# A change to a kernel

A Trainium2 kernel in raw Bass. Each change is traced through the code before it is run; then its result is given, and at the end why.

## The inputs

From the reference program:

~~~python
D_MODEL = 2048
BATCH = 1
SEQ = 256
DEPTH = 2
N_MIXERS = 2
HEAD_DIM = 64
N_HEADS = D_MODEL // HEAD_DIM
SWA_KV_HEADS = 8
SWA_GROUP = N_HEADS // SWA_KV_HEADS
WINDOW = 128
BLOCK = 128
ROPE_THETA = 500000.0
ROT_DIM = HEAD_DIM // 4
D_FF = int(math.ceil((8 * D_MODEL / 3) / 256) * 256)
N_SWA = (DEPTH + 1) // 2
N_FOX = DEPTH // 2
RMS_EPS = 1e-6
kernel_name = "hybrid_swa_sink_fox_swiglu_sandwich"
_drawn_inputs = setup_inputs
def setup_inputs(seed: int = 0) -> dict:
    key = jax.random.key(seed)
    ks = jax.random.split(key, 10)
    f32 = jnp.float32
    x = jax.random.normal(ks[0], (BATCH, SEQ, D_MODEL), f32)
    positions = jnp.broadcast_to(jnp.arange(SEQ, dtype=jnp.int32), (BATCH, SEQ)).astype(jnp.int32)
    norm_gains = 1.0 + 0.05 * jax.random.normal(ks[1], (DEPTH, 4, D_MODEL), f32)
    swa_in_dim = (N_HEADS + 2 * SWA_KV_HEADS) * HEAD_DIM
    swa_w_in = jax.random.normal(ks[2], (N_SWA, D_MODEL, swa_in_dim), f32) * D_MODEL ** -0.5
    swa_sinks = 0.5 * jax.random.normal(ks[3], (N_SWA, N_HEADS), f32)
    swa_w_out = jax.random.normal(ks[4], (N_SWA, N_HEADS * HEAD_DIM, D_MODEL), f32) * (N_HEADS * HEAD_DIM) ** -0.5
    fox_in_dim = 3 * N_HEADS * HEAD_DIM + N_HEADS
    fox_w_in = jax.random.normal(ks[5], (N_FOX, D_MODEL, fox_in_dim), f32) * D_MODEL ** -0.5
    fox_b_f = 2.0 + 0.5 * jax.random.normal(ks[6], (N_FOX, N_HEADS), f32)
    fox_w_out = jax.random.normal(ks[7], (N_FOX, N_HEADS * HEAD_DIM, D_MODEL), f32) * (N_HEADS * HEAD_DIM) ** -0.5
    ffn_w_gate_up = jax.random.normal(ks[8], (DEPTH, D_MODEL, 2 * D_FF), f32) * D_MODEL ** -0.5
    ffn_w_down = jax.random.normal(ks[9], (DEPTH, D_FF, D_MODEL), f32) * D_FF ** -0.5
    return {"x": x, "positions": positions, "norm_gains": norm_gains,
            "swa_w_in": swa_w_in, "swa_sinks": swa_sinks, "swa_w_out": swa_w_out,
            "fox_w_in": fox_w_in, "fox_b_f": fox_b_f, "fox_w_out": fox_w_out,
            "ffn_w_gate_up": ffn_w_gate_up, "ffn_w_down": ffn_w_down}
def setup_inputs(seed=0):
    import zlib
    import numpy as np
    out = dict(_drawn_inputs(seed))
    spreads = {}
    factors = {}
    for name, (base, spread) in spreads.items():
        noise = np.random.default_rng([zlib.crc32(name.encode()), seed]).standard_normal(out[name].shape)
        drawn = base * np.exp(spread * noise) if base else spread * noise
        out[name] = __import__('jax').numpy.asarray(drawn.astype(out[name].dtype))
    for name, factor in factors.items():
        out[name] = (out[name] * factor).astype(out[name].dtype)
    return out
~~~

## The kernel

This version passes the check below. Parts that the changes do not touch are left out, as marked.

~~~python
from contextlib import ExitStack
import concourse.bass as bass
import numpy as np
from concourse import mybir
from concourse.alu_op_type import AluOpType as ALU
F32 = mybir.dt.float32
F32R = mybir.dt.float32r
I32 = mybir.dt.int32
ACT = mybir.ActivationFunctionType
AX = mybir.AxisListType
P = 128
D = 2048
SEQ = 256
NT = SEQ // P
KT = D // P
CH = 512
NC_D = D // CH
DH = 64
NH = D // DH
GH = CH // DH
NG = NH // GH
# ... lines 22 to 25 left out
HALF = ROT // 2
# ... lines 27 to 31 left out
UT = 16
STEPS = NT * UT
RING = 24
STAGE = 8
PAIR = 2
NSTAGE = STAGE // PAIR
LOOP_UNITS = 3
LT = LOOP_UNITS * UT
SWA_UNITS = 2 + NG
FOX_UNITS = 3 * NG
U_SWA = 0
U_SWA_OUT = U_SWA + SWA_UNITS
U_FFN = [U_SWA_OUT + NC_D, 0]
U_FOX = U_FFN[0] + 3 * FG
# ... lines 46 to 53 stand in the diff
X_STEPS = (8, 11, 14, 18)
X_REST_STEPS = (10, 13, 16, 20)
# ... lines 56 to 62 stand in the diff
    if not last:
        return s // UT, s % UT
    if s < 24:
        return s // 12, s % 12
    return (s - 24) // 4, 12 + s % 4
def transposes_in_order():
    number = {}
    def use(*key):
        number[key] = len(number)
# ... lines 72 to 93 stand in the diff
TR = transposes_in_order()
TR_LOOP = TR[("qk", U_FOX + 6, 0)] - TR[("qk", U_FOX + 3, 0)]
def build(nc, x, positions, norm_gains, swa_w_in, swa_sinks, swa_w_out,
          fox_w_in, fox_b_f, fox_w_out, ffn_w_gate_up, ffn_w_down, out):
    with ExitStack() as ctx:
        def sb(name, shape, dt=F32):
            return ctx.enter_context(nc.sbuf_tensor(name, shape, dt))
        def sem(name):
            return ctx.enter_context(nc.semaphore(name))
        ring_hi = sb("ring_hi", [P, RING, CH], F32R)
        ring_lo = sb("ring_lo", [P, RING, CH], F32R)
        stage = sb("stage", [P, STAGE, CH])
        x_sb = sb("x_sb", [P, NT, D])
        a_hi = sb("a_hi", [P, KT, SEQ], F32R)
        a_lo = sb("a_lo", [P, KT, SEQ], F32R)
        ident = sb("ident", [P, P])
        mask = sb("mask", [P, 3, P])
# ... lines 111 to 114 left out
        sinks_p = sb("sinks_p", [P, NH])
        b_f = sb("b_f", [P, NH])
        ones = sb("ones", [P, 1])
        inv_freq = sb("inv_freq", [P, HALF])
        half_pow = sb("half_pow", [P, 1])
        pos_i = sb("pos_i", [P, NT], I32)
        pos_f = sb("pos_f", [P, NT])
        ssq = sb("ssq", [P, NT, NC_D])
        xsq = sb("xsq", [P, NT])
        post_ms = sb("post_ms", [P, NT])
        post_r = sb("post_r", [P, NT])
        pre_ms = sb("pre_ms", [P, NT])
        pre_r = sb("pre_r", [P, NT])
        carrier = sb("carrier", [P, 1])
# ... lines 129 to 136 stand in the diff
        base = arena.manual_sbuf_range[0] if arena.manual_sbuf_range else nc.lookup_mloc(arena).addr
        base = (base + 127) // 4096 * 4096 + 3968 if base % 4096 > 3968 else base // 4096 * 4096 + 3968
        def at(name, offset, shape, dt=F32):
            return nc.alloc_sbuf_tensor_at(name, shape, dt, offset=base + offset)
        o_t = at("o_t", 0, [P, KT, SEQ])
        stg = at("stg", 16 * KB, [P, NT, CH])
# ... lines 143 to 151 stand in the diff
        h_hi = at("h_hi", 0, [P, 4, SEQ], F32R)
        h_lo = at("h_lo", 4 * KB, [P, 4, SEQ], F32R)
        h_sb = at("h_sb", 8 * KB, [P, NT, CH])
        fg_raw = at("fg_raw", 0, [P, KT, NH])
        fg_hi = at("fg_hi", 2 * KB, [P, KT, NH], F32R)
        fg_lo = at("fg_lo", 4 * KB, [P, KT, NH], F32R)
        tri = at("tri", 6 * KB, [P, P])
        fz = at("fz", 7 * KB, [P, 6, NT, NH])
        cum_t = at("cum_t", 9 * KB, [NH, SEQ])
# ... lines 161 to 163 left out
        bank = [ctx.enter_context(nc.psum_tensor(f"bank{b}", [P, CH], F32)) for b in range(8)]
        main = bank[0:4]
        o_ps, tr_ps = bank[2], bank[3]
        s_ps = bank[4:6]
        xt_ps = bank[6:8]
        x_ps = [bank[b] for b in (6, 7, 4, 5)]
        x_loaded = [sem(f"x_loaded{n}") for n in range(NT * NC_D)]
        gains_loaded, pos_loaded, sinks_loaded, bf_loaded, sinks_turned = (
            sem(n) for n in ("gains_loaded", "pos_loaded", "sinks_loaded", "bf_loaded", "sinks_turned"))
        consts_made, gains_tr, gains_made, trig_step, rope_made = (sem(n) for n in ("consts_made", "gains_tr", "gains_made", "trig_step", "rope_made"))
        ident_made, rope_part = sem("ident_made"), sem("rope_part")
        raw_loaded = [sem(f"raw_loaded{k}") for k in range(NSTAGE)]
        hi_ready, lo_ready, tile_used = sem("hi_ready"), sem("lo_ready"), sem("tile_used")
        proj_done, proj_read, roped = sem("proj_done"), sem("proj_read"), sem("roped")
# ... lines 178 to 185 stand in the diff
        ht_done, ht_hi, ht_lo = sem("ht_done"), sem("ht_hi"), sem("ht_lo")
        down_done, y_added, y_squared = sem("down_done"), sem("y_added"), sem("y_squared")
        gb_loaded, post_sum, post_mean, post_rstd = sem("gb_loaded"), sem("post_sum"), sem("post_mean"), sem("post_rstd")
        y_gained, x_new = sem("y_gained"), sem("x_new")
        x_sum = sem("x_sum")
        x_squared, pre_mean, pre_rstd = sem("x_squared"), sem("pre_mean"), sem("pre_rstd")
        xt_done, xt_hi, xt_lo = sem("xt_done"), sem("xt_hi"), sem("xt_lo")
        fg_loaded, fg_hi_made, fg_lo_made, fg_done = sem("fg_loaded"), sem("fg_hi_made"), sem("fg_lo_made"), sem("fg_done")
        zt_read, z_done = sem("zt_read"), sem("z_done")
        fz_dve, fz_act, tri_made, cum_done, cum_made, cum_stored = (sem(n) for n in ("fz_dve", "fz_act", "tri_made", "cum_done", "cum_made", "cum_stored"))
        cum_loaded = [sem(f"cum_loaded{k}") for k in range(4)]
        biased, stored = sem("biased"), sem("stored")
        cum_dram = nc.dram_tensor("cum_scratch", (NH, SEQ), F32, kind="Internal").ap()
        def weights(u, i, pr):
            def cols(w, first, row=0):
# ... lines 201 to 204 left out
            if u < U_FFN[0]:
                G, half = divmod(pr, 2)
# ... lines 207 to 209 left out
            if u < U_FOX or u >= U_FFN[1]:
                layer = 0 if u < U_FOX else 1
                g, part = divmod(u - U_FFN[layer], 3)
# ... lines 213 to 218 left out
            if u < U_FOX_OUT:
                c, part = divmod(u - U_FOX, 3)
                return cols(fox_w_in[0], c * CH + (D, 2 * D, 0)[part] + i * CH)
            return cols(fox_w_out[0], CH * (u - U_FOX_OUT))
        def loads_before(pair):
            turn = pair // NSTAGE + 1
# ... lines 225 to 241 left out
        def tok(t):
            return slice(t * P, (t + 1) * P)
# ... lines 244 to 260 left out
        def ffn_part(u):
            for layer in range(2):
                if U_FFN[layer] <= u < U_FFN[layer] + 3 * FG:
                    return (layer, *divmod(u - U_FFN[layer], 3))
            return None
        def attended(u):
            if 3 <= u <= 6:
                return u - 3
# ... lines 269 to 277 stand in the diff
            return u in (0, 2, 3, 4, 5) or (U_FOX <= u < U_FOX_OUT and (u - U_FOX) % 3 != 1)
        def qk_transposed(u, s):
            if u <= 1:
                return [(0, t) for t in range(NT) if (u, s) == (1, 14 + 6 * t)]
            found = []
            if holds_qk(u) and s == (28 if u == U_FOX else 24 if attended(u) is None else STD["qk0"]):
                found.append((u, 0))
            if holds_qk(u - 1) and s == (LAST if u == U_SWA_OUT or u == U_FOX_OUT else STD)["tr"]:
# ... lines 286 to 314 left out
        def _(sp):
            def load_x(t, q):
                sp.dma_start(x_sb[:, t, col(q)], x[0, tok(t), col(q)]).then_inc(x_loaded[2 * q + t], 16)
            def unit(u, i):
                for pr in range(UT // PAIR):
                    if u == 0:
                        load_x(pr % 2, pr // 2)
                    pair = u * (UT // PAIR) + pr
                    slot = pair % NSTAGE
                    if pair >= NSTAGE:
                        sp.wait_ge(raw_loaded[slot], 16)
                        sp.wait_ge(lo_ready, PAIR * (pair - NSTAGE + 1) + LT * i)
                    to = stage[:, slot * PAIR:(slot + 1) * PAIR, :]
                    if U_SWA_OUT <= u < U_FFN[0]:
                        for a, rows in enumerate(weights(u, i, pr)):
                            sp.dma_start(to[DH * a:DH * (a + 1)], rows).then_inc(raw_loaded[slot], 16)
# ... lines 331 to 333 left out
            for t in range(NT):
                for q in range(NC_D):
                    sp.wait_ge(x_new, 8 * 3 + 4 * t + q + 1)
                    sp.dma_start(out[0, tok(t), col(q)], x_sb[:, t, col(q)]).then_inc(stored, 16)
            sp.wait_ge(stored, 16 * NT * NC_D)
        @block.scalar
        def _(act):
            act.dma_start(gains_in[:, :], norm_gains.rearrange("l g (k p) -> (l g k) p", p=P)).then_inc(gains_loaded, 16)
            def round_tile(u, i, j):
                n = u * UT + j
                pair = n // PAIR
                if j % PAIR == 0:
                    act.wait_ge(raw_loaded[pair % NSTAGE], loads_before(pair) + 16 * LT // STAGE * i)
# ... lines 347 to 350 left out
                if row is None:
                    nc.scalar.activation(ring_hi[:, n % RING, :], src, ACT.Identity).then_inc(hi_ready, 1)
# ... lines 353 to 355 left out
            def x_heads(b, t, q):
                n, ps = x_part(b, t, q)
                act.wait_ge(xt_done, n + 1)
                nc.scalar.activation(a_hi[:, 4 * q:4 * q + 4, tok(t)],
                                     ps[:, :].rearrange("p (k m) -> p k m", k=4), ACT.Identity).then_inc(xt_hi, 1)
            def x_squares(b, t):
                act.wait_ge(xt_done, x_part(b, t, NC_D - 1)[0] + 1)
                nc.scalar.activation(y_sb[:, t, :], x_sb[:, t, :], ACT.Square, accum_out=xsq[:, t:t + 1]).then_inc(x_squared, 1)
            def chunk_squares(t, q):
                nc.scalar.activation(y_sb[:, t, col(q)], x_sb[:, t, col(q)], ACT.Square,
                                     accum_out=ssq[:, t, q:q + 1]).then_inc(x_squared, 1)
            def read_projection(u, i, t):
                wait_swept(act, u, i, t)
                n = out_chunk(u)
                if n is not None:
                    nc.scalar.activation(y_sb[:, t, col(n)], main[t][:, :], ACT.Identity)
                    nc.scalar.activation(main[t][:, :], main[t][:, :], ACT.Square,
                                         accum_out=ssq[:, t, n:n + 1]).then_inc(proj_read, 1)
                    return
                act.wait_ge(pre_rstd, (0 if u < U_FOX else 4) + t + 1)
                if is_v(u):
                    if u > U_FOX + 1:
                        act.wait_ge(pv_done, 2 * (NG + (u - U_FOX) // 3) + 2 * i)
                    dst = v_sb[:, t, :]
                else:
                    before = stg_before(u, t)
                    if before is not None:
                        act.wait_ge(tr_done, before + 1 + TR_LOOP * i)
                    dst = stg[:, t, :]
                src = main[t][:, :]
                if 0 < u < U_FOX and not is_v(u):
                    dst = dst.rearrange("p (h a d) -> p a h d", a=2, d=DH)
                    src = src.rearrange("p (a h d) -> p a h d", a=2, d=DH)
                nc.scalar.activation(dst, src, ACT.Identity, scale=pre_r[:, t:t + 1]).then_inc(proj_read, 1)
# ... lines 390 to 417 stand in the diff
                    for k in range(KT):
                        nc.scalar.activation(fg_hi[:, k, :], fg_raw[:, k, :], ACT.Identity,
                                             scale=g_t[:, 4 * KT + k:4 * KT + k + 1]).then_inc(fg_hi_made, 1)
                if s == FG_STEPS["exp"]:
                    act.wait_ge(fz_dve, 2)
                    nc.scalar.activation(fz[:, 2], fz[:, 1], ACT.Exp).then_inc(fz_act, 1)
                    act.wait_ge(fz_act, 1)
                    nc.scalar.activation(fz[:, 3], fz[:, 2], ACT.Ln, bias=1.0).then_inc(fz_act, 1)
            def unit(u, i):
                ffn = ffn_part(u)
                G = attended(u)
                when = LAST if u in (U_SWA_OUT, U_FOX_OUT) else STD
                first_of_ffn = ffn and ffn[1:] == (0, 0)
                for s in range(STEPS):
# ... lines 432 to 437 left out
                    if ffn is None:
                        if u in (U_SWA_OUT, U_FOX_OUT):
                            for kp, t in LATE_O.get(s, ()):
                                o_heads(0 if u < U_FOX else 1, kp, t)
                            if s == 28:
                                read_projection(u, i, 0)
                        elif u > 0 and s == 16:
                            read_projection(u, i, 0)
# ... lines 446 to 461 stand in the diff
                        if part == 1 and s in (0, 2):
                            t = s // 2
                            wait_swept(act, u - 1, i, t)
                            act.wait_ge(pre_rstd, 2 * (2 * layer + 1) + t + 1)
# ... lines 466 to 469 left out
                        if (part, s) in ((1, 21), (2, 5)):
                            t = 0 if part == 1 else 1
                            act.wait_ge(ht_done, 2 * f + t + 1 + 2 * i)
                            nc.scalar.activation(h_hi[:, :, tok(t)], xt_ps[t][:, :].rearrange("p (k m) -> p k m", k=4),
                                                 ACT.Identity).then_inc(ht_hi, 1)
# ... lines 475 to 492 left out
            def squares_of_y(b, t, n):
                f = (b // 2) * FG - 1
                act.wait_ge(y_added, 8 * f + 4 * t + n + 1)
                nc.scalar.activation(main[n][:, :], y_sb[:, t, col(n)], ACT.Square,
                                     accum_out=ssq[:, t, n:n + 1]).then_inc(y_squared, 1)
# ... lines 498 to 512 left out
        def _(dve):
            def rest_tile(u, i, j):
# ... lines 515 to 517 left out
                src, hi, lo = stage[:, n % STAGE, :], ring_hi[:, n % RING, :].bitcast(F32), ring_lo[:, n % RING, :]
                if row is None:
                    nc.vector.tensor_tensor(lo, src, hi, ALU.subtract).then_inc(lo_ready, 1)
                else:
                    nc.vector.scalar_tensor_tensor(out=lo, in0=src, scalar=g_t[:, row * KT + j:row * KT + j + 1], in1=hi,
                                                   op0=ALU.mult, op1=ALU.subtract).then_inc(lo_ready, 1)
            def x_rests(b, t, q):
                n, ps = x_part(b, t, q)
                dve.wait_ge(xt_hi, n + 1)
                hi = a_hi[:, 4 * q:4 * q + 4, tok(t)].bitcast(F32)
                nc.vector.tensor_tensor(a_lo[:, 4 * q:4 * q + 4, tok(t)], ps[:, :].rearrange("p (k m) -> p k m", k=4),
                                        hi, ALU.subtract).then_inc(xt_lo, 1)
            def x_mean(b, t):
                if b == 0:
                    dve.wait_ge(x_squared, NT * NC_D)
                    nc.vector.tensor_reduce(xsq[:, t:t + 1], ssq[:, t, :], AX.X, ALU.add).then_inc(x_sum, 1)
# ... lines 534 to 536 left out
                nc.vector.tensor_scalar(pre_ms[:, t:t + 1], xsq[:, t:t + 1], 1.0 / D, EPS, ALU.mult, ALU.add).then_inc(pre_mean, 1)
            def y_mean(b, t):
# ... lines 539 to 542 left out
                nc.vector.tensor_reduce(post_ms[:, t:t + 1], ssq[:, t, :], AX.X, ALU.add).then_inc(post_sum, 1)
                dve.wait_ge(post_sum, 2 * (b - 1) + t + 1)
                nc.vector.tensor_scalar(post_ms[:, t:t + 1], post_ms[:, t:t + 1], 1.0 / D, EPS, ALU.mult, ALU.add).then_inc(post_mean, 1)
            def y_gain(b, t, q):
# ... lines 547 to 551 left out
                nc.vector.tensor_tensor(y_sb[:, t, col(q)], y_sb[:, t, col(q)], g_b[:, col(q)], ALU.mult).then_inc(y_gained, 1)
            def residual_sum(b, t, q):
# ... lines 554 to 556 left out
                nc.vector.scalar_tensor_tensor(out=x_sb[:, t, col(q)], in0=y_sb[:, t, col(q)], scalar=post_r[:, t:t + 1],
                                               in1=x_sb[:, t, col(q)], op0=ALU.mult, op1=ALU.add).then_inc(x_new, 1)
            def read_transposed(u, i, t):
                n = TR[("qk", u, t)]
                dve.wait_ge(tr_done, n + 1 + TR_LOOP * i)
# ... lines 562 to 573 stand in the diff
                b = (2 * m + a) % 4
                j = head_slot(G, m, a)
                if G < NG:
                    if G > 0 or m >= 2:
                        dve.wait_ge(pt_done, n - 3 if m >= 2 else GH * G)
                    init = sinks[:, GH * G + 4 * a + m:GH * G + 4 * a + m + 1]
                    add = mask[:, :, :].rearrange("p a b -> p (a b)")
                else:
# ... lines 582 to 618 stand in the diff
                    for k in range(KT):
                        dve.wait_ge(fg_hi_made, k + 1)
                        nc.vector.scalar_tensor_tensor(out=fg_lo[:, k, :], in0=fg_raw[:, k, :],
                                                       scalar=g_t[:, 4 * KT + k:4 * KT + k + 1], in1=fg_hi[:, k, :].bitcast(F32),
                                                       op0=ALU.mult, op1=ALU.subtract).then_inc(fg_lo_made, 1)
                if s == FG_STEPS["copy"]:
                    dve.wait_ge(fg_done, 1)
                    nc.vector.tensor_copy(cum_t[:, :], s_ps[0][0:NH, 0:SEQ]).then_inc(zt_read, 1)
                if s == FG_STEPS["z"]:
# ... lines 628 to 635 left out
                    nc.vector.scalar_tensor_tensor(out=fz[:, 1], in0=fz[:, 0], scalar=-1.0, in1=fz[:, 0],
                                                   op0=ALU.mult, op1=ALU.min).then_inc(fz_dve, 1)
# ... lines 638 to 641 left out
            def read_cumulated():
                dve.wait_ge(cum_done, 1)
                dve.wait_ge(z_done, 1)
                nc.vector.tensor_scalar(cum_t[:, :], s_ps[0][0:NH, 0:SEQ], -1.0 / SCALE, None, ALU.mult).then_inc(cum_made, 1)
            def unit(u, i):
                ffn = ffn_part(u)
                G = attended(u)
                when = LAST if u in (U_SWA_OUT, U_FOX_OUT) else STD
                for s in range(STEPS):
# ... lines 651 to 677 left out
                    if ffn is None:
# ... lines 679 to 682 left out
                        if u in (U_SWA_OUT, U_FOX_OUT):
                            layer = 0 if u < U_FOX else 1
                            for kp, t in LATE_O.get(s, ()):
                                o_rests(layer, kp, t)
                        if U_FOX <= u <= U_FOX + 1:
                            forget_gate(s + STEPS * (u - U_FOX))
# ... lines 689 to 710 stand in the diff
                        if (part, s) in ((1, 17), (2, 1)):
                            t = 0 if part == 1 else 1
                            dve.wait_ge(gate_read, 2 * f + t + 1 + 2 * i)
                            wait_swept(dve, u if part == 1 else u - 1, i, t)
                            nc.vector.scalar_tensor_tensor(out=h_sb[:, t, :], in0=main[2 + t][:, :], scalar=pre_r[:, t:t + 1],
                                                           in1=h_sb[:, t, :], op0=ALU.mult, op1=ALU.mult).then_inc(hidden, 1)
                        if (part, s) in ((1, 22), (2, 6)):
                            t = 0 if part == 1 else 1
                            dve.wait_ge(ht_hi, 2 * f + t + 1 + 2 * i)
                            nc.vector.tensor_tensor(h_lo[:, :, tok(t)], xt_ps[t][:, :].rearrange("p (k m) -> p k m", k=4),
                                                    h_hi[:, :, tok(t)].bitcast(F32), ALU.subtract).then_inc(ht_lo, 1)
# ... lines 722 to 728 left out
            def add_y(u, f, i, g, k):
                t, n = divmod(k, NC_D)
                wait_swept(dve, u, i, t, n)
                dst = y_sb[:, t, col(n)]
                if g == 0:
                    nc.vector.tensor_copy(dst, main[n][:, :]).then_inc(y_added, 1)
                else:
                    dve.wait_ge(y_added, 8 * (f - 1) + k + 1 + 8 * i)
                    nc.vector.tensor_tensor(dst, main[n][:, :], dst, ALU.add).then_inc(y_added, 1)
# ... lines 738 to 768 left out
            nc.vector.tensor_copy(g_t[:, :], tr_ps[:, 0:P]).then_inc(gains_made, 1)
# ... lines 770 to 778 left out
            for h in range(2):
                part = slice(h * HALF, (h + 1) * HALF)
# ... lines 781 to 786 left out
            nc.vector.tensor_copy(sinks_p[:, :].rearrange("p (g m a) -> p g m a", g=NG, a=2),
                                  sinks[:, :].rearrange("p (g a m) -> p g m a", g=NG, a=2)).then_inc(sinks_turned, 1)
# ... lines 789 to 795 left out
        def _(pool):
            nc.gpsimd.memset(ident[:, :], 0.0).then_inc(ident_made, 1)
# ... lines 798 to 817 left out
            def rstd(src, dst, t, meaned, count, done):
                pool.wait_ge(meaned, count)
                nc.gpsimd.tensor_tensor(dst[:, t:t + 1], src[:, t:t + 1], half_pow[:, :], ALU.pow).then_inc(done, 1)
            def post(b, t):
                rstd(post_ms, post_r, t, post_mean, 2 * (b - 1) + t + 1, post_rstd)
            def rope(u, t):
# ... lines 824 to 829 left out
                c = rope_c[:, t, :].unsqueeze(1).to_broadcast([P, GH, ROT])
                s1 = rope_s[:, t, 0:HALF].unsqueeze(1).to_broadcast([P, GH, HALF])
                s2 = rope_s[:, t, HALF:ROT].unsqueeze(1).to_broadcast([P, GH, HALF])
                nc.gpsimd.tensor_tensor(tmp[:, :, 0:HALF], v[:, :, HALF:ROT], s1, ALU.mult)
                nc.gpsimd.tensor_tensor(tmp[:, :, HALF:ROT], v[:, :, 0:HALF], s2, ALU.mult).then_inc(rope_part, 1)
                n = 2 * (2 * r + t)
                pool.wait_ge(rope_part, n + 1)
# ... lines 837 to 850 stand in the diff
            def bias(c, i, j):
                n = GH * c + j
                pool.wait_ge(cum_loaded[j % 4], 16 * (GH // 4 * c + j // 4 + 1) + 16 * (GH // 4) * i)
# ... lines 854 to 871 stand in the diff
            for t in range(NT):
                rstd(pre_ms, pre_r, t, pre_mean, t + 1, pre_rstd)
# ... lines 874 to 885 stand in the diff
                load_gains(2 * layer + 1)
                for b in (2 * layer + 1, 2 * layer + 2):
                    post(b, 0)
# ... lines 889 to 898 left out
                if layer == 0:
# ... lines 900 to 906 left out
                    pool.wait_ge(y_gained, 16)
                    with pool.Fori(0, NG) as c:
                        for j in range(4):
# ... lines 910 to 917 stand in the diff
            def product(dst, hi_a, lo_a, hi_w, lo_w, start, stop):
                nc.tensor.matmul(dst, hi_a, hi_w, start=start, stop=False)
                nc.tensor.matmul(dst, hi_a, lo_w, start=False, stop=False)
                return nc.tensor.matmul(dst, lo_a, hi_w, start=False, stop=stop)
# ... lines 922 to 932 left out
            def free_tr(n, i):
                if n >= 1:
                    pe.wait_ge(tr_read, n + TR_LOOP * i)
            def transpose_qk(u, i, t):
                if u < U_FOX:
                    pe.wait_ge(roped, 2 * max(u - 1, 0) + t + 1)
                else:
                    pe.wait_ge(proj_read, 2 * mixer_unit(u) + t + 1 + 6 * i)
                free_tr(TR[("qk", u, t)], i)
# ... lines 942 to 954 stand in the diff
                if m == 0:
                    pe.wait_ge(tr_read, TR[("qk", qk_unit(G), 1)] + 1 + TR_LOOP * i)
                if n >= 2:
                    pe.wait_ge(row_maxed, n + GH * i)
                b = G if G < NG else m
                for lo, hi, keys in ((0, P, P), (P, SEQ, SEQ)):
                    for a in range(2):
                        rows = slice(DH * a, DH * (a + 1))
                        last = nc.tensor.matmul(s_ps[a][:, lo:lo + keys], q_t[rows, m, lo:hi], k_t[rows, b, 0:keys], start=True, stop=True)
                        if lo:
                            last.then_inc(scored, 1)
# ... lines 966 to 972 stand in the diff
                        last = nc.tensor.transpose(xt_ps[a][:, k * P:(k + 1) * P], prob[:, (2 * m + a) % 4, k * P:(k + 1) * P], ident[:, :])
# ... lines 974 to 981 stand in the diff
                            pe.wait_ge(pt_read, n + a + 1 + GH * i)
                        v0 = DH * (2 * G + a) if G < NG else DH * (2 * m + a)
                        dst = o_ps[DH * a:DH * (a + 1), SEQ * (m % 2) + P * part:SEQ * (m % 2 + 1)]
                        last = nc.tensor.matmul(dst, v_sb[:, part, v0:v0 + DH], prob_t[:, a, lo:hi], start=part == 0, stop=part == 1)
                if m % 2:
                    last.then_inc(pv_done, 1)
            def qk_unit(G):
                return 2 + G if G < NG else U_FOX + 3 * (G - NG) + 2
# ... lines 990 to 1005 left out
            def cumulate():
                pe.wait_ge(fz_dve, 3)
                pe.wait_ge(tri_made, 2)
                dst = s_ps[0]
                nc.tensor.matmul(dst[0:NH, 0:P], fz[:, 4, 0, :], tri[:, :], start=True, stop=True)
                nc.tensor.matmul(dst[0:NH, P:SEQ], fz[:, 4, 0, :], ones[:, :].to_broadcast([P, P]), start=True, stop=False)
                nc.tensor.matmul(dst[0:NH, P:SEQ], fz[:, 4, 1, :], tri[:, :], start=False, stop=True).then_inc(cum_done, 1)
            def input_block(u, s, t, j, last_order):
# ... lines 1014 to 1016 left out
                if last_order and j % 2 == 0:
                    pe.wait_ge(ot_lo[t], 8 * (0 if u < U_FOX else 1) + j // 2 + 1)
            def accumulator(u, i, t, j):
# ... lines 1020 to 1029 left out
                layer, g, part = ffn
                f = layer * FG + g
                if part < 2:
                    n = 2 * part + t
                    if j == 0:
                        if g > 0:
                            pe.wait_ge(y_added, 8 * (f - 1) + 4 + n + 1 + 8 * i)
                        elif part == 0:
                            pe.wait_ge(proj_read, 2 * mixer_unit(U_FFN[layer] - 1) + t + 1)
# ... lines 1039 to 1048 left out
            def unit(u, i):
# ... lines 1050 to 1052 left out
                when = LAST if last_order else STD
                down = ffn is not None and ffn[2] == 2
                for s in range(STEPS):
# ... lines 1056 to 1062 left out
                    dst = accumulator(u, i, t, j)
                    a_h, a_l, k = (h_hi, h_lo, j % 4) if down else (a_hi, a_lo, j)
                    n_k = 4 if down else KT
                    last = product(dst[:, :], a_h[:, k, tok(t)], a_l[:, k, tok(t)], ring_hi[:, n % RING, :], ring_lo[:, n % RING, :],
# ... lines 1067 to 1069 left out
                    elif k == n_k - 1:
                        if ffn is None:
                            done = proj_done
                        else:
# ... lines 1074 to 1092 stand in the diff
                        if s + STEPS * (u - U_FOX) == FG_STEPS["gate"]:
                            forget_gate()
                        if s + STEPS * (u - U_FOX) == FG_STEPS["turn"]:
                            transpose_gates()
# ... lines 1097 to 1112 left out
            nc.tensor.transpose(tr_ps[:, 0:P], gains_in[:, :], ident[:, :]).then_inc(gains_tr, 1)
# ... lines 1114 to 1127 left out
~~~

## The check

Each version is built for the chip and then run in the instruction-level simulator with its race detector on. The run must end, and the outputs must be finite and agree with the reference within bounds. A version can fail by a data race, a semaphore race, a deadlock, NaN or inf, wrong values, a read of memory that it has not written, or a refusal by the build. The simulator fills memory that was never written with NaN and refuses most reads of bytes that still belong to an earlier tile. The race detector takes semaphore waits and drains, with what follows from them, as order. Queue order serves between TensorE's matmuls and transposes, except in the row-tile case below; on another engine it does not order a compute instruction's write after an earlier compute instruction's read, whatever the distance. It also counts as data races, when nothing orders them, two engines on one PSUM bank and 32-partition quadrant, reads included; two matmuls from different row tiles of one tiling mode into one bank and quadrant; and two Pool instructions in which different Q7 cores both read or both write the same 16 partitions, the cores being counted from each operand's start partition. A wait on an engine's compute instruction covers its earlier compute instructions. Most reads of SBUF or PSUM bytes last written under another tensor's name are refused, padding included.

## Change 1, to the kernel above

~~~diff
--- before.py
+++ after.py
@@ -46,8 +46,8 @@
 U_FOX_OUT = U_FOX + FOX_UNITS
 U_FFN[1] = U_FOX_OUT + NC_D
 U_END = U_FFN[1] + 3 * FG
-STD = dict(tr=4, first=6, every=4, o0=18, qk0=21, o1=26)
-LAST = dict(tr=2, first=3, every=3, o0=12, o1=18)
+STD = dict(tr=4, first=6, every=4, norm=4, turn=6, pv=8, qk0=21)
+LAST = dict(tr=4, first=6, every=3, norm=3, turn=5, pv=7)
 HP = GH // 2
 X0_STEPS = (22, 24, 26, 28)
 X0_REST_STEPS = (24, 26, 28, 30)
@@ -56,7 +56,7 @@
 FG_STEPS = dict(split=34, gate=42, copy=44, turn=46, z=48, exp=50, log=52, cumulate=56, read=57)
 EARLY_O = {20 + 2 * kp: kp for kp in range(5)}
 LATE_O = {0: [(5, 0), (0, 1)], 2: [(1, 1)], 4: [(2, 1)], 6: [(3, 1)], 8: [(4, 1)], 10: [(5, 1)],
-          20: [(6, 0), (6, 1)], 24: [(7, 0), (7, 1)]}
+          16: [(6, 0), (6, 1)], 22: [(7, 0), (7, 1)]}
 def step_order(s, first=False, last=False):
     if first:
         return s // 4 % 2, s // 8 * 4 + s % 4
@@ -72,22 +72,14 @@
     for u in range(SWA_UNITS + 1):
         if u in (1, 3, 4, 5, 6):
             use("qk", {1: 0}.get(u, u - 1), 1)
-        if u >= 3:
-            use("o", u - 3, 0)
         if u in (0, 2, 3, 4, 5):
             use("qk", u, 0)
-        if u >= 3:
-            use("o", u - 3, 1)
     for c in range(NG + 1):
         u = U_FOX + 3 * c
         if c > 0:
             use("qk", u - 1, 1)
-            use("o", NG + c - 1, 0)
         if c < NG:
             use("qk", u, 0)
-        if c > 0:
-            use("o", NG + c - 1, 1)
-        if c < NG:
             use("qk", u, 1)
             use("qk", u + 2, 0)
     return number
@@ -129,8 +121,6 @@
         row_mx = sb("row_mx", [P, GH, NT])
         neg_mx = sb("neg_mx", [P, GH, NT])
         den = sb("den", [P, GH, NT])
-        sink_e = sb("sink_e", [P, GH, NT])
-        den_all = sb("den_all", [P, GH, NT])
         rden = sb("rden", [P, GH, NT])
         KB = 1024
         arena = sb("arena", [P, 51 * 1024 // 4])
@@ -143,9 +133,8 @@
         v_sb = at("v_sb", 20 * KB, [P, NT, CH])
         k_t = at("k_t", 24 * KB, [P, GH // 2, SEQ])
         q_t = at("q_t", 28 * KB, [P, GH // 2, SEQ])
-        prob = at("prob", 32 * KB, [P, 4, 3 * P])
-        prob_t = at("prob_t", 38 * KB, [P, 2, 3 * P])
-        rden_w = at("rden_w", 45 * KB, [P, NT, CH // 2])
+        prob = at("prob", 32 * KB, [P, 4, 3 * P + NT])
+        prob_t = at("prob_t", 45 * KB, [P, 2, 3 * P])
         cum_b = at("cum_b", 41 * KB, [P, 4, SEQ])
         y_sb = at("y_sb", 16 * KB, [P, NT, D])
         g_b = at("g_b", 32 * KB, [P, D])
@@ -178,8 +167,7 @@
         tr_done, tr_read = sem("tr_done"), sem("tr_read")
         scored, row_maxed, maxed, exped = sem("scored"), sem("row_maxed"), sem("maxed"), sem("exped")
         pt_done, pt_read, pv_done = sem("pt_done"), sem("pt_read"), sem("pv_done")
-        sink_diff, sink_exp, den_added, den_inverted = (sem(n) for n in ("sink_diff", "sink_exp", "den_added", "den_inverted"))
-        divided, den_wide = sem("divided"), sem("den_wide")
+        sink_set, den_inverted, normed, o_read = (sem(n) for n in ("sink_set", "den_inverted", "normed", "o_read"))
         ot_hi = [sem(f"ot_hi{t}") for t in range(NT)]
         ot_lo = [sem(f"ot_lo{t}") for t in range(NT)]
         gate_done, gate_read, up_done, hidden = sem("gate_done"), sem("gate_read"), sem("up_done"), sem("hidden")
@@ -269,9 +257,18 @@
             if U_FOX + 3 <= u <= U_FOX_OUT and (u - U_FOX) % 3 == 0:
                 return NG + (u - U_FOX) // 3 - 1
             return None
-        def pair_step(when, s, k):
-            m, rest = divmod(s - when["first"], when["every"])
-            return m - k if rest == 0 and 0 <= m - k < HP else None
+        def pair_step(when, s, stage=None):
+            m, rest = divmod(s - when["first"] - (when[stage] if stage else 0), when["every"])
+            return m if rest == 0 and 0 <= m < HP else None
+        def columns(t, sink=False):
+            first = t * (P + 1)
+            return slice(first, first + (t + 1) * P + sink)
+        def outputs_read(G, half):
+            return 2 * (G - G // NG) + half
+        def head_outputs(kp, t):
+            if kp // 2 == NG - 1:
+                return o_ps[:, :].rearrange("p (k m) -> p k m", k=2)[:, :, tok(t)]
+            return o_t[:, 2 * kp:2 * kp + 2, tok(t)]
         def head_slot(G, m, a):
             return 2 * m + a
         def holds_qk(u):
@@ -390,28 +387,33 @@
             def exponentials(G, i, m, a):
                 n = GH * G + 2 * m + a
                 act.wait_ge(maxed, n + 1 + GH * i)
+                sink = G < NG
+                if sink:
+                    act.wait_ge(sink_set, HP * G + m + 1)
                 b = (2 * m + a) % 4
                 j = head_slot(G, m, a)
-                nc.scalar.activation(prob[:, b, 0:P], prob[:, b, 0:P], ACT.Exp, bias=neg_mx[:, j, 0:1],
-                                     accum_out=den[:, j, 0:1])
-                nc.scalar.activation(prob[:, b, P:3 * P], prob[:, b, P:3 * P], ACT.Exp, bias=neg_mx[:, j, 1:2],
-                                     accum_out=den[:, j, 1:2]).then_inc(exped, 1)
-            def sink_terms(G, g4):
-                if G < NG:
-                    act.wait_ge(sink_diff, 2 * G + g4 + 1)
-                    nc.scalar.activation(sink_e[:, 4 * g4:4 * g4 + 4, :], sink_e[:, 4 * g4:4 * g4 + 4, :],
-                                         ACT.Exp).then_inc(sink_exp, 1)
-            def read_spread(G, i, g4):
-                act.wait_ge(tr_done, TR[("o", G, g4)] + 1 + TR_LOOP * i)
+                for t in range(NT):
+                    cols = columns(t, sink)
+                    last = nc.scalar.activation(prob[:, b, cols], prob[:, b, cols], ACT.Exp, bias=neg_mx[:, j, t:t + 1],
+                                                accum_out=den[:, j, t:t + 1])
+                last.then_inc(exped, 1)
+            def read_probabilities(G, i, m):
+                for a in range(2):
+                    act.wait_ge(pt_done, GH * G + 2 * m + a + 1 + GH * i)
+                    nc.scalar.activation(prob_t[:, a, :], xt_ps[a][:, 0:3 * P], ACT.Identity).then_inc(pt_read, 1)
+            def read_output(G, i, g4):
+                act.wait_ge(pv_done, 2 * G + g4 + 1 + 2 * i)
                 first = 4 * (G % NG) + 2 * g4 + 4 * i
-                nc.scalar.activation(o_t[:, bass.ds(first, 2), :], tr_ps[:, :].rearrange("p (k m) -> p k m", k=2),
-                                     ACT.Identity).then_inc(tr_read, 1)
+                nc.scalar.activation(o_t[:, bass.ds(first, 2), :], o_ps[:, :].rearrange("p (k m) -> p k m", k=2),
+                                     ACT.Identity).then_inc(o_read, 1)
             def o_heads(layer, kp, t):
                 G, g4 = divmod(kp, 2)
-                act.wait_ge(divided, 2 * (NG * layer + G) + g4 + 1)
+                if G == NG - 1:
+                    act.wait_ge(pv_done, 2 * (NG * layer + G) + g4 + 1)
+                else:
+                    act.wait_ge(o_read, outputs_read(NG * layer + G, g4) + 1)
                 wait_swept(act, (U_SWA_OUT, U_FOX_OUT)[layer] - 1, 0, t)
-                nc.scalar.activation(a_hi[:, 2 * kp:2 * kp + 2, tok(t)], o_t[:, 2 * kp:2 * kp + 2, tok(t)],
-                                     ACT.Identity).then_inc(ot_hi[t], 1)
+                nc.scalar.activation(a_hi[:, 2 * kp:2 * kp + 2, tok(t)], head_outputs(kp, t), ACT.Identity).then_inc(ot_hi[t], 1)
             def forget_gate(s):
                 if s == FG_STEPS["split"]:
                     act.wait_ge(fg_loaded, 16)
@@ -446,16 +448,18 @@
                         if U_FOX <= u <= U_FOX + 1:
                             forget_gate(s + STEPS * (u - U_FOX))
                     if G is not None:
-                        m = pair_step(when, s, 0)
+                        m = pair_step(when, s, "turn")
+                        if m is not None:
+                            read_probabilities(G, i, m)
+                        m = pair_step(when, s)
                         if m is not None:
                             exponentials(G, i, m, 0)
-                        if s in (when["o0"], when["o1"]):
-                            read_spread(G, i, (when["o0"], when["o1"]).index(s))
-                        m = pair_step(when, s - 1, 0)
+                        m = pair_step(when, s, "pv")
+                        if m in (1, 3) and (G + 1) % NG:
+                            read_output(G, i, m // 2)
+                        m = pair_step(when, s - 1)
                         if m is not None:
                             exponentials(G, i, m, 1)
-                            if m % 2:
-                                sink_terms(G, m // 2)
                     if ffn:
                         layer, g, part = ffn
                         f = layer * FG + g
@@ -562,12 +566,6 @@
                 is_k = u in (0, U_FOX) or (u > U_FOX and (u - U_FOX) % 3 == 0)
                 dst = k_t if is_k else q_t
                 nc.vector.tensor_copy(dst[:, :, tok(t)], tr_ps[:, :].rearrange("p (k m) -> p k m", k=GH // 2)).then_inc(tr_read, 1)
-            def divide_output(G, i, g4):
-                dve.wait_ge(tr_read, TR[("o", G, g4)] + 1 + TR_LOOP * i)
-                dve.wait_ge(pv_done, 2 * G + g4 + 1 + 2 * i)
-                first = 4 * (G % NG) + 2 * g4 + 4 * i
-                o = o_t[:, bass.ds(first, 2), :]
-                nc.vector.tensor_tensor(o, o_ps[:, :].rearrange("p (k m) -> p k m", k=2), o, ALU.mult).then_inc(divided, 1)
             def masked_max(G, i, m, a):
                 n = GH * G + 2 * m + a
                 dve.wait_ge(scored, n + 1 + GH * i)
@@ -582,37 +580,29 @@
                     dve.wait_ge(biased, n - GH * NG + 1 + GH * i)
                     nc.vector.memset(carrier[:, :], 0.0)
                     init = LOWEST
-                    add = prob[:, b, :]
+                    add = None
                 for t, (lo, hi) in enumerate(((0, P), (P, 3 * P))):
-                    last = nc.vector.tensor_tensor_reduce(out=prob[:, b, lo:hi], in0=s_ps[a][:, lo:hi], in1=add[:, lo:hi],
+                    dst = prob[:, b, columns(t)]
+                    last = nc.vector.tensor_tensor_reduce(out=dst, in0=s_ps[a][:, lo:hi], in1=dst if add is None else add[:, lo:hi],
                                                           scale=SCALE, scalar=init, op0=ALU.add, op1=ALU.max,
                                                           accum_out=row_mx[:, j, t:t + 1])
                 last.then_inc(row_maxed, 1)
                 dve.wait_ge(row_maxed, n + 1 + GH * i)
                 nc.vector.tensor_scalar(neg_mx[:, j, :], row_mx[:, j, :], -1.0, None, ALU.mult).then_inc(maxed, 1)
-            def read_probabilities(G, i, m, a):
-                dve.wait_ge(pt_done, GH * G + 2 * m + a + 1 + GH * i)
-                nc.vector.tensor_copy(prob_t[:, a, :], xt_ps[a][:, 0:3 * P]).then_inc(pt_read, 1)
-            def sink_difference(G, g4):
-                if G < NG:
-                    h = GH * G + 4 * g4
-                    dve.wait_ge(maxed, h + 4)
-                    nc.vector.tensor_tensor(sink_e[:, 4 * g4:4 * g4 + 4, :], neg_mx[:, 4 * g4:4 * g4 + 4, :],
-                                            sinks_p[:, h:h + 4].unsqueeze(2).to_broadcast([P, 4, NT]), ALU.add).then_inc(sink_diff, 1)
-            def denominators(G, i, g4):
-                n = 2 * G + g4
-                part = slice(4 * g4, 4 * g4 + 4)
-                dve.wait_ge(exped, GH * G + 4 * g4 + 4 + GH * i)
-                if G < NG:
-                    dve.wait_ge(sink_exp, n + 1)
-                    nc.vector.tensor_tensor(den_all[:, part, :], den[:, part, :], sink_e[:, part, :], ALU.add).then_inc(den_added, 1)
-                    dve.wait_ge(den_added, n + 1)
-                    nc.vector.reciprocal(rden[:, part, :], den_all[:, part, :]).then_inc(den_inverted, 1)
-                else:
-                    nc.vector.reciprocal(rden[:, part, :], den[:, part, :]).then_inc(den_inverted, 1)
+            def normalise(G, i, m):
+                dve.wait_ge(exped, GH * G + 2 * m + 2 + GH * i)
+                pair = slice(2 * m, 2 * m + 2)
+                nc.vector.reciprocal(rden[:, pair, :], den[:, pair, :]).then_inc(den_inverted, 1)
+                dve.wait_ge(den_inverted, HP * G + m + 1 + HP * i)
+                for a in range(2):
+                    p = prob[:, (2 * m + a) % 4, :]
+                    j = head_slot(G, m, a)
+                    for t in range(NT):
+                        last = nc.vector.tensor_scalar(p[:, columns(t)], p[:, columns(t)], rden[:, j, t:t + 1], None, ALU.mult)
+                    last.then_inc(normed, 1)
             def o_rests(layer, kp, t):
                 dve.wait_ge(ot_hi[t], 8 * layer + kp + 1)
-                nc.vector.tensor_tensor(a_lo[:, 2 * kp:2 * kp + 2, tok(t)], o_t[:, 2 * kp:2 * kp + 2, tok(t)],
+                nc.vector.tensor_tensor(a_lo[:, 2 * kp:2 * kp + 2, tok(t)], head_outputs(kp, t),
                                         a_hi[:, 2 * kp:2 * kp + 2, tok(t)].bitcast(F32), ALU.subtract).then_inc(ot_lo[t], 1)
             def forget_gate(s):
                 if s == FG_STEPS["split"]:
@@ -689,22 +679,13 @@
                         if s + STEPS * (u - U_FOX) == FG_STEPS["read"]:
                             read_cumulated()
                     if G is not None:
-                        m = pair_step(when, s, 0)
+                        m = pair_step(when, s, "norm")
+                        if m is not None:
+                            normalise(G, i, m)
+                        m = pair_step(when, s)
                         if m is not None:
                             masked_max(G, i, m, 0)
                             masked_max(G, i, m, 1)
-                            if m % 2:
-                                sink_difference(G, m // 2)
-                        m = pair_step(when, s, 1)
-                        if m is not None:
-                            read_probabilities(G, i, m, 0)
-                            read_probabilities(G, i, m, 1)
-                        m = pair_step(when, s, 2)
-                        if m in (0, 2):
-                            denominators(G, i, m // 2)
-                        m = pair_step(when, s - 1, 2)
-                        if m in (1, 3):
-                            divide_output(G, i, m // 2)
                     if ffn:
                         layer, g, part = ffn
                         f = layer * FG + g
@@ -837,14 +818,13 @@
                 nc.gpsimd.tensor_tensor(v[:, :, 0:ROT], v[:, :, 0:ROT], c, ALU.mult).then_inc(rope_part, 1)
                 pool.wait_ge(rope_part, n + 2)
                 nc.gpsimd.tensor_tensor(v[:, :, 0:ROT], v[:, :, 0:ROT], tmp[:, :, :], ALU.add).then_inc(roped, 1)
-            def widen(G, i, g4):
-                n = 2 * G + g4
-                pool.wait_ge(den_inverted, n + 1 + 2 * i)
-                if n > 0:
-                    pool.wait_ge(tr_done, TR[("o", G, 0) if g4 else ("o", G - 1, 1)] + 1 + TR_LOOP * i)
-                of_heads = rden[:, 4 * g4:4 * g4 + 4, :].rearrange("p j t -> p t j").unsqueeze(3).to_broadcast([P, NT, 4, DH])
-                nc.gpsimd.tensor_tensor(rden_w[:, :, :].rearrange("p t (j d) -> p t j d", d=DH), of_heads,
-                                        ones[:, 0:1].unsqueeze(2).unsqueeze(3).to_broadcast([P, NT, 4, DH]), ALU.mult).then_inc(den_wide, 1)
+            def set_sinks(G, m):
+                h = GH * G + 2 * m
+                if h >= 4:
+                    pool.wait_ge(exped, h - 2)
+                b = 2 * m % 4
+                nc.gpsimd.tensor_copy(prob[:, b:b + 2, P:3 * P + NT:2 * P + 1],
+                                      sinks_p[:, h:h + 2].unsqueeze(2).to_broadcast([P, 2, NT])).then_inc(sink_set, 1)
             def load_cum(c, i, j):
                 pool.dma_start(cum_b[:, j % 4, :], cum_dram[bass.ds(GH * c + j + GH * i, 1), :].to_broadcast([P, SEQ])).then_inc(
                     cum_loaded[j % 4], 16)
@@ -854,18 +834,13 @@
                 pool.wait_ge(pt_done, GH * NG + (n - 3 if j >= 4 else GH * c) + GH * i)
                 cb = cum_b[:, j % 4, :]
                 pb = prob[:, j % 4, :]
-                nc.gpsimd.tensor_tensor(pb[:, 0:P], cb[:, 0:P], mask[:, 0, :], ALU.add)
-                nc.gpsimd.tensor_copy(pb[:, P:2 * P], cb[:, 0:P])
-                nc.gpsimd.tensor_tensor(pb[:, 2 * P:3 * P], cb[:, P:SEQ], mask[:, 2, :], ALU.add).then_inc(biased, 1)
+                later = pb[:, columns(1)]
+                nc.gpsimd.tensor_tensor(pb[:, columns(0)], cb[:, 0:P], mask[:, 0, :], ALU.add)
+                nc.gpsimd.tensor_copy(later[:, 0:P], cb[:, 0:P])
+                nc.gpsimd.tensor_tensor(later[:, P:SEQ], cb[:, P:SEQ], mask[:, 2, :], ALU.add).then_inc(biased, 1)
                 if j + 4 < GH:
                     pool.wait_ge(biased, n + 1 + GH * i)
                     load_cum(c, i, j + 4)
-            def widen_looped(c, g4):
-                pool.wait_ge(den_inverted, 2 * NG + g4 + 1 + 2 * c)
-                pool.wait_ge(tr_done, TR[("o", NG, 0)] + 1 + TR_LOOP * c if g4 else TR[("qk", U_FOX + 2, 0)] + 1 + TR_LOOP * c)
-                of_heads = rden[:, 4 * g4:4 * g4 + 4, :].rearrange("p j t -> p t j").unsqueeze(3).to_broadcast([P, NT, 4, DH])
-                nc.gpsimd.tensor_tensor(rden_w[:, :, :].rearrange("p t (j d) -> p t j d", d=DH), of_heads,
-                                        ones[:, 0:1].unsqueeze(2).unsqueeze(3).to_broadcast([P, NT, 4, DH]), ALU.mult).then_inc(den_wide, 1)
             def load_gains(b):
                 layer, which = divmod(b - 1, 2)
                 pool.dma_start(g_b[:, :], norm_gains[layer, 2 * which + 1, :].partition_broadcast(P)).then_inc(gb_loaded, 16)
@@ -874,12 +849,13 @@
             pool.wait_ge(rope_made, 2)
             for u in (0, 2, 3, 4, 5, 6):
                 if u >= 3:
-                    widen(u - 3, 0, 0)
+                    set_sinks(u - 3, 2)
+                    set_sinks(u - 3, 3)
                 if u < 6:
                     rope(u, 0)
-                if u >= 3:
-                    widen(u - 3, 0, 1)
-                if u < 6:
+                    if u >= 2:
+                        set_sinks(u - 2, 0)
+                        set_sinks(u - 2, 1)
                     rope(u, 1)
             for layer in range(2):
                 pool.wait_ge(pv_done, 2 * NG * (layer + 1))
@@ -910,8 +886,6 @@
                             load_cum(0, c, j)
                         for j in range(GH):
                             bias(0, c, j)
-                        for g4 in range(2):
-                            widen_looped(c, g4)
                         pool.wait_ge(biased, GH * c + GH)
         @block.tensor
         def _(pe):
@@ -942,13 +916,6 @@
                 src = stg[:, t, :]
                 for k in range(GH // 2):
                     last = nc.tensor.transpose(tr_ps[:, k * P:(k + 1) * P], src[:, k * P:(k + 1) * P], ident[:, :])
-                last.then_inc(tr_done, 1)
-            def spread_denominators(G, i, g4):
-                pe.wait_ge(den_wide, 2 * G + g4 + 1 + 2 * i)
-                free_tr(TR[("o", G, g4)], i)
-                for k in range(2):
-                    for t in range(NT):
-                        last = nc.tensor.transpose(tr_ps[:, (2 * k + t) * P:(2 * k + t + 1) * P], rden_w[:, t, k * P:(k + 1) * P], ident[:, :])
                 last.then_inc(tr_done, 1)
             def scores(G, i, m):
                 n = GH * G + 2 * m
@@ -966,7 +933,7 @@
             def transpose_p(G, i, m):
                 for a in range(2):
                     n = GH * G + 2 * m + a
-                    pe.wait_ge(exped, n + 1 + GH * i)
+                    pe.wait_ge(normed, n + 1 + GH * i)
                     if n >= 2:
                         pe.wait_ge(pt_read, n - 1 + GH * i)
                     for k in range(3):
@@ -974,8 +941,11 @@
                     last.then_inc(pt_done, 1)
             def times_v(G, i, m):
                 n = GH * G + 2 * m
-                if m % 2 == 0 and n > 0:
-                    pe.wait_ge(divided, n // 4 + 2 * i)
+                if m == 2 and (G + 1) % NG == 0:
+                    for t in range(NT):
+                        pe.wait_ge(ot_lo[t], 8 * (G // NG) + 7)
+                elif m % 2 == 0 and n > 0:
+                    pe.wait_ge(o_read, outputs_read(G, m // 2) + 2 * i)
                 for part, (lo, hi) in enumerate(((0, 2 * P), (2 * P, 3 * P))):
                     for a in range(2):
                         if part == 0:
@@ -1074,19 +1044,15 @@
                             done = (gate_done, up_done, down_done)[ffn[2]]
                         last.then_inc(done, 1)
                     if G is not None:
-                        m = pair_step(when, s, 0)
+                        m = pair_step(when, s)
                         if m is not None:
                             scores(G, i, m)
-                        m = pair_step(when, s, 2)
+                        m = pair_step(when, s, "pv")
                         if m is not None:
                             times_v(G, i, m)
-                        m = pair_step(when, s, 1)
+                        m = pair_step(when, s, "turn")
                         if m is not None:
                             transpose_p(G, i, m)
-                        if s == when["o0"]:
-                            spread_denominators(G, i, 0)
-                        if s == when["o1"]:
-                            spread_denominators(G, i, 1)
                     if ffn is None:
                         for v, t in qk_transposed(u, s):
                             transpose_qk(v, i, t)
~~~

### Trace

1. Hunks in order.
- STD/LAST: steps `norm`, `turn`, `pv`; `tr` of LAST goes 2 to 4. LATE_O: kp 6 and 7 go to steps 16 and 22.
- `transposes_in_order`: the "o" keys go, so TR and TR_LOOP renumber.
- `sink_e`, `den_all` removed.
- `prob` widens to `3 * P + NT` = 386 columns; `prob_t` moves to 45 KB; `rden_w` removed.
- Semaphores `sink_set`, `normed`, `o_read` replace the divide and spread ones.
- Helpers `pair_step`, `columns`, `outputs_read`, `head_outputs`.
- ACT: `exponentials` over `columns`; `read_probabilities`, `read_output`, `o_heads`; schedule.
- DVE: `masked_max` destinations; `normalise`; divide removed; `o_rests`; schedule.
- Pool: `set_sinks`, shifted `bias`, widen removed, call order.
- PE: spread removed, `transpose_p` wait on `normed`, `times_v` waits, schedule.

2. Step tables. STD puts scores at s = 6, 10, 14, 18, norm at 10, 14, 18, 22, turn at 12, 16, 20, 24, pv at 14, 18, 22, 26. LAST puts scores at 6, 9, 12, 15, norm at 9, 12, 15, 18, turn at 11, 14, 17, 20, pv at 13, 16, 19, 22. Step order for the last units reaches j = 12 at s = 24, so kp 6 is needed at 24 and kp 7 at 26. `o_heads` for kp 6 at 16 and kp 7 at 22 meet pv of m = 1 and m = 3 at the same steps.

3. Could the LAST order hang? PE pv of m = 2 at s = 19 waits `ot_lo[t]` for `8 * (G // NG) + 7`, the seventh kp of each t. EARLY_O gives kp 0 to 4 for t = 0, LATE_O the fifth and sixth, so kp 6 is the seventh for both t. ACT reaches it at s = 16 after `pv_done` of m = 1, whose `pt_read` came from ACT at s = 14. DVE `o_rests` at 16 waits only `ot_hi`. No cycle appears in the printed lines.

4. TR renumbering. SWA: "qk" users only, with K/Q transposes and `read_transposed` both taking TR by key. In the loop the period is the four "qk" entries per c step minus none: (u-1, 1), (u, 0), (u, 1), (u+2, 0), so TR_LOOP = 4. `tr_read` now comes only from DVE, and `free_tr` counts the same numbering. Closed.

5. Space. `prob` takes 4 × 386 × 4 = 6176 bytes, from 32 KB to 38 KB + 32. `cum_b` spans 41 to 45 KB. `prob_t` takes 3072 bytes, 45 to 48 KB. The arena holds 51 KB, less the alignment shift, which depends on tensors in left-out lines. Whether the last bytes of `prob_t` pass the arena's end is not decided by printed lines.

6. Column layout. `columns(t)` starts at `t * (P + 1)`. For t = 0 it is 0:128, with sink 0:129. For t = 1 it is 129:385, with sink 129:386. So sinks stand at 128 and 385. `set_sinks` writes `P:3 * P + NT:2 * P + 1`, which is 128:386:257, that is 128 and 385. Max, exponentials, `normalise` and `bias` all follow `columns`. `den` sums the sink's exponential through `accum_out`, so no separate sink term is needed.

7. Which readers of `prob` remain? PE `transpose_p` keeps the line `prob[:, (2 * m + a) % 4, k * P:(k + 1) * P]`. The hunk around it changes only the wait to `normed` and ends at `for k in range(3):`; the next hunk starts at `last.then_inc(pt_done, 1)`. So the reads are 0:128, 128:256 and 256:384. The intended probabilities of query tile 1 are 129:385. Does any other line move them? `normalise` scales in place, and ACT copies `xt_ps[a][:, 0:3 * P]` straight through.

8. Value effect. For k = 1, the first row of the transpose is column 128, the unnormalised sink exponential of query tile 0; the real keys of tile 1 are shifted by one against `v_sb`, and column 384 is dropped. `times_v` would multiply each key's weight by the next key's value. These are wrong sums in every head, not rounding.

9. Order effect on column 128. For G = 0 and slots 0 and 1, PE `transpose_p(0, 0, 0)` waits `normed` 1 and 2 and reads column 128. Pool at u = 3 runs `set_sinks(0, 2)`: h = 4, b = 0, with `pool.wait_ge(exped, h - 2)`, that is `exped` at least 2. It then writes columns 128 and 385 of slots 0 and 1. Is the PE read ordered before that write? `exped` 2 comes from ACT's exponentials of m = 0, before DVE `normalise` and before the PE read. Pool waits on neither `normed` nor `pt_done` here; its previous calls are `set_sinks(0, 0)`, `set_sinks(0, 1)` and `rope(2, 1)`, none of which follows this transpose.

10. Is the write ordered before the read instead? PE waits `normed`, from DVE `normalise` of m = 0, which waits `exped` 2 and `den_inverted`. ACT waits `sink_set` 3 only for `exponentials` of m = 2, later than m = 0, and `normed` 1 and 2 do not depend on it. Pool's third `sink_set` therefore lies beside the PE read with no semaphore path either way. The Trainium skill's overview says engines run in parallel and synchronise only through semaphores, so this is a race on any schedule.

11. Would the missing wait be harmless under the intended reads? With the second and third transposes inside 129:385, no PE access would touch 128 or 385, and `exped` alone would free the sink cells. ACT is their last reader. The overlap arises from the unshifted index, and the two findings share one cause.

12. Other slot reuse. `masked_max` for m ≥ 2 waits `pt_done` at n - 3, covering the previous reader of that slot; at m = 3, a = 0, that is 8G + 3, the transpose of n = 8G + 2. It closes. For the fox layer, `bias` never writes column 128, while `g_b` at 32 KB has covered those bytes since; the unshifted transpose would then read bytes last written under `g_b`. That is a later read.

13. `sinks_p` is now read by Pool and written by DVE with `sinks_turned`. Pool's wait on it, if any, is in left-out lines; Pool does wait `pre_mean`, which DVE signals, but the place of `x_mean` against the copy is not printed. No finding rests on it. The three-dimensional copy is a legal SBUF-to-SBUF Pool operation.

14. Weighing: the first conflict met is at u = 3, G = 0, between Pool's `set_sinks(0, 2)` and PE's transpose of slots 0 and 1 at column 128. It needs no particular timing, since neither side waits on the other. The shifted keys would also give wrong outputs, but only the comparison at the end would show that, and the fox read of `g_b` bytes comes much later. The forecast is a data race, with wrong values as the alternative.

Verdict before the run: it fails with a data race (chance of passing: 3 in 100).

### Result

The version failed with a data race.

~~~text
RaceCondition: Single-core race (core 0)
READ(prob_54) without proper synchronization with prior op WRITE(prob_54) which is Pool instruction #45, but this READ is only synchronized with Pool instructions through #44.
Prior Instruction I-7470 :  PL TensorCopy wait:S[exped]>=2 out=[dt.float32@prob_54_set+128:[[1544, 128], [386, 2], [257, 2]]] in=[dt.float32@sinks_p_set+4:[[32, 128], [1, 2], [0, 2]]]  update:S[sink_set]++1
Current Instruction I-8201 :  PE Matmult out=[dt.float32@bank6_set+128:[[512, 128], [1, 128]]] in=[dt.float32@ident_set:[[128, 128], [1, 128]], dt.float32@prob_54_set+128:[[1544, 128], [1, 128]]] start_tensor_calc=True stop_tensor_calc=True is_transpose=True tile_size=(128, 128) tile_position=(0, 0) 
~~~

## Trying a fix

Steps 7 to 11 found it. PE's I-8201 reads prob_54+128; Pool's I-7470, instruction #45, writes there after exped>=2. Shift the second and third transposes by one. Separately, ACT and DVE may read final-half o_ps together; ACT must wait for ot_lo[0].

~~~diff
--- before.py
+++ after.py
@@ -414,4 +414,6 @@
                     act.wait_ge(o_read, outputs_read(NG * layer + G, g4) + 1)
                 wait_swept(act, (U_SWA_OUT, U_FOX_OUT)[layer] - 1, 0, t)
+                if G == NG - 1 and t > 0:
+                    act.wait_ge(ot_lo[0], 8 * layer + kp + 1)
                 nc.scalar.activation(a_hi[:, 2 * kp:2 * kp + 2, tok(t)], head_outputs(kp, t), ACT.Identity).then_inc(ot_hi[t], 1)
             def forget_gate(s):
@@ -938,5 +940,6 @@
                         pe.wait_ge(pt_read, n - 1 + GH * i)
                     for k in range(3):
-                        last = nc.tensor.transpose(xt_ps[a][:, k * P:(k + 1) * P], prob[:, (2 * m + a) % 4, k * P:(k + 1) * P], ident[:, :])
+                        first = k * P + min(k, 1)
+                        last = nc.tensor.transpose(xt_ps[a][:, k * P:(k + 1) * P], prob[:, (2 * m + a) % 4, first:first + P], ident[:, :])
                     last.then_inc(pt_done, 1)
             def times_v(G, i, m):
~~~

The transposes read 0:128, 129:257 and 257:385, so neither sink cell is touched and keys match v_sb again. The added ACT wait separates its t = 1 read of o_ps from DVE's t = 0 read; DVE reaches that increment from ot_hi[0], already given, so no cycle is seen. The arena's end and the left-out parts of the schedule remain the main risks. Chance of passing: 80 in 100.

The patched version passed the check.

The run confirms the two edits together; it was not made on a chip, and neither edit was run alone. The first cures the misread sink cell and restores the keys. The second orders reads of `o_ps` that the lines leave unordered, and gives up, for kp 6 and 7, ACT's t = 1 rounding beside DVE's t = 0 subtraction. The change's aim is kept. The arena's end and the schedule were worries about left-out lines, and nothing failed there.

## Why change 1 failed

The check's rule, which takes semaphore waits and drains as order, decides the race on `prob`: `exped` orders Pool after ACT's reads and says nothing of PE. Before the change, the three blocks of `prob` were contiguous, the sink term stood apart in `sink_e`, and Pool wrote `prob` only in `bias`, behind `pt_done`.

A second rule concerns `o_ps`: two engines on one PSUM bank and quadrant count as a race when nothing orders them, reads included. Before the change DVE alone read that bank for the heads, in `divide_output`, and ACT's `o_heads` read `o_t` in SBUF. With `head_outputs` both read bank 2 for the last group, and `ot_hi[0]` does not order ACT's t = 1 read against DVE's t = 0 read.

On a chip. The Trainium skill's overview calls unsynced concurrent access a real hazard, and the shifted read is wrong on any timing. The skill's PSUM page reports that colliding reads of one bank and quadrant raise an error and mostly return wrong data.

The trace in hindsight. The forecast was right. Steps 7, 9 and 10 decided it: the unshifted read, the `exped` 2 release, and no path from `sink_set` 3 to the m = 0 transpose.

Step 3 is false in "LATE_O the fifth and sixth": for t = 0 it adds only `(5, 0)`, the sixth, before kp 6; for t = 1 it gives all six. The seventh-kp conclusion stands.

Step 3 tested only for a hang. It missed that for kp 6 and 7 ACT's t = 1 read of `o_ps` and DVE's t = 0 read share bank 2 unordered. By the check's rule that is another race, though no run reported it.

Steps 5 and 13 rested on left-out lines; the passing run raises neither. The shifted keys of step 8 and the `g_b` read of step 12 were never reached by a run, and the patched version has neither.

To carry over. When a buffer's layout gains cells between blocks, recompute the index of every remaining reader, unchanged lines included, and check that the semaphore releasing the new cells covers every engine whose reads reach them. When a read moves to PSUM, check it also against other engines' reads of that bank.
